# A change to a kernel

A Trainium2 kernel in raw Bass. Each change is traced through the code before it is run; then its result is given, and at the end why.

## The inputs

From the reference program:

~~~python
D_MODEL = 1024
BATCH = 1
SEQ = 2048
DEPTH = 1
CHUNK = 64
HEAD_DIM = 64
SB_WIDTH = D_MODEL // 2
N_SB_HEADS = SB_WIDTH // HEAD_DIM
POOL_WINDOWS = (2, 4, 8, 16)
N_POOL_GROUPS = len(POOL_WINDOWS)
POOL_WIDTH = D_MODEL // 2
POOL_GROUP_DIM = POOL_WIDTH // N_POOL_GROUPS
N_BRANCHES = 2
MIX_PROJ_WIDTH = 3 * SB_WIDTH + POOL_WIDTH + N_BRANCHES * D_MODEL
Q_BLOCK = 128
N_EXPERT_GROUPS = 4
EXPERTS_PER_GROUP = 8
N_EXPERTS = N_EXPERT_GROUPS * EXPERTS_PER_GROUP
TOP_K_INNER = 2
D_EXPERT = D_MODEL // 2
MOE_BLOCK = 256
N_MOD = 6
EPS = 1e-6
kernel_name = 'hybrid_stickbreak_pool_hmoe_block'
_drawn_inputs = setup_inputs
def setup_inputs(seed: int = 0) -> dict:
    key = jax.random.key(seed)
    ks = jax.random.split(key, 20)
    f32 = jnp.float32
    def nrm(k, shape, scale):
        return jax.random.normal(k, shape, f32) * scale
    L = DEPTH
    return {
        'x': nrm(ks[0], (BATCH, SEQ, D_MODEL), 1.0),
        'c': nrm(ks[1], (BATCH, D_MODEL), 1.0),
        'norm1_g': 1.0 + nrm(ks[2], (L, D_MODEL), 0.05),
        'norm2_g': 1.0 + nrm(ks[3], (L, D_MODEL), 0.05),
        'w_ada': nrm(ks[4], (L, D_MODEL, N_MOD * D_MODEL), 0.5 * D_MODEL ** -0.5),
        'b_ada': nrm(ks[5], (L, N_MOD * D_MODEL), 0.01),
        'w_in': nrm(ks[6], (L, D_MODEL, MIX_PROJ_WIDTH), D_MODEL ** -0.5),
        'pool_w': nrm(ks[7], (L, N_POOL_GROUPS, POOL_GROUP_DIM, POOL_GROUP_DIM), POOL_GROUP_DIM ** -0.5),
        'pool_scale': 1.0 + nrm(ks[8], (L, POOL_WIDTH), 0.1),
        'w_branch_sb': nrm(ks[9], (L, SB_WIDTH, D_MODEL), SB_WIDTH ** -0.5),
        'w_branch_pool': nrm(ks[10], (L, POOL_WIDTH, D_MODEL), POOL_WIDTH ** -0.5),
        'w_out': nrm(ks[11], (L, D_MODEL, D_MODEL), D_MODEL ** -0.5),
        'w_route_group': nrm(ks[12], (L, D_MODEL, N_EXPERT_GROUPS), D_MODEL ** -0.5),
        'b_route_group': nrm(ks[13], (L, N_EXPERT_GROUPS), 0.01),
        'w_route_expert': nrm(ks[14], (L, N_EXPERT_GROUPS, D_MODEL, EXPERTS_PER_GROUP), D_MODEL ** -0.5),
        'b_route_expert': nrm(ks[15], (L, N_EXPERT_GROUPS, EXPERTS_PER_GROUP), 0.01),
        'w_exp_gate': nrm(ks[16], (L, N_EXPERTS, D_MODEL, D_EXPERT), D_MODEL ** -0.5),
        'w_exp_up': nrm(ks[17], (L, N_EXPERTS, D_MODEL, D_EXPERT), D_MODEL ** -0.5),
        'w_exp_down': nrm(ks[18], (L, N_EXPERTS, D_EXPERT, D_MODEL), D_EXPERT ** -0.5),
        'norm_f_g': 1.0 + nrm(ks[19], (D_MODEL,), 0.05),
    }
def setup_inputs(seed=0):
    import zlib
    import numpy as np
    out = dict(_drawn_inputs(seed))
    spreads = {}
    factors = {'norm1_g': 4.256,
     'norm2_g': 3.151,
     'b_ada': 4.518,
     'pool_scale': 3.355,
     'b_route_group': 8.0,
     'b_route_expert': 8.0}
    for name, (base, spread) in spreads.items():
        noise = np.random.default_rng([zlib.crc32(name.encode()), seed]).standard_normal(out[name].shape)
        drawn = base * np.exp(spread * noise) if base else spread * noise
        out[name] = __import__('jax').numpy.asarray(drawn.astype(out[name].dtype))
    for name, factor in factors.items():
        out[name] = (out[name] * factor).astype(out[name].dtype)
    return out
~~~

## The kernel

This version passes the check below. Parts that the changes do not touch are left out, as marked.

~~~python
from contextlib import ExitStack
import concourse.bass as bass
from concourse import mybir
ALU = mybir.AluOpType
ACT = mybir.ActivationFunctionType
AX_X = mybir.AxisListType.X
F32 = mybir.dt.float32
I32 = mybir.dt.int32
U32 = mybir.dt.uint32
F32R = mybir.dt.float32r
ds = bass.ds
P = 128
SEQ, D = 2048, 1024
KD = D // P
TILES = SEQ // P
BANK = 512
HD = 64
SBW = D // 2
PAIRS = SBW // P
POOLW = D // 2
GROUPS = 4
WINDOWS = (2, 4, 8, 16)
PAD = 16
EPS = 1e-6
EG, EPG = 4, 8
NE = EG * EPG
F = D // 2
KF = F // P
BLOCKS = 2 * SEQ // P + NE
K_OFF, V_OFF, P_OFF, GS_OFF, GP_OFF = SBW, 2 * SBW, 3 * SBW, 3 * SBW + POOLW, 3 * SBW + POOLW + D
class Scope:
    numbers = []
    def __init__(self, nc, stack, tag):
        self.nc, self.stack, self.tag = nc, stack, tag
    def sb(self, name, shape, dt=F32):
        return self.stack.enter_context(self.nc.sbuf_tensor(f"{self.tag}_{name}", shape, dt))
    def ps(self, name, shape, dt=F32):
        return self.stack.enter_context(self.nc.psum_tensor(f"{self.tag}_{name}", shape, dt))
    def sem(self, name):
        handle = self.stack.enter_context(self.nc.semaphore(f"{self.tag}_{name}"))
        self.numbers.append(handle.num)
        return handle
    def sems(self, name, n):
        return [self.sem(f"{name}{k}") for k in range(n)]
# ... lines 45 to 50 left out
        def _(pool):
            pool.sem_clear(range(first, end))
# ... lines 53 to 55 left out
        filled, cut, ints, floats = s.sem("filled"), s.sem("cut"), s.sem("ints"), s.sem("floats")
        iota_i = s.sb("iota_i", [P, P], I32)
        block = stack.enter_context(nc.Block())
# ... lines 59 to 79 left out
def modulation_phase(nc, ins, mod1, mod2, gate2):
    SLOTS_W, N = 3, 6 * D // BANK
    with ExitStack() as stack:
# ... lines 83 to 89 left out
        w_loaded = s.sems("w_loaded", SLOTS_W)
# ... lines 91 to 94 left out
        block = stack.enter_context(nc.Block())
        @block.sync
        def _(sp):
            sp.dma_start(c_col[:], ins["c"][0].rearrange("(p k) -> p k", k=KD)).then_inc(c_loaded, 16)
            sp.dma_start(mod1[:], ins["b_ada"][0:1, 0:2 * D].partition_broadcast(P)).then_inc(b_loaded, 16)
            sp.dma_start(mod2[:], ins["b_ada"][0:1, 2 * D:5 * D].partition_broadcast(P)).then_inc(b_loaded, 16)
            sp.dma_start(gate2[:], ins["b_ada"][0:1, 5 * D:].partition_broadcast(P)).then_inc(b_loaded, 16)
            with sp.Fori(0, N // SLOTS_W) as i:
                for u in range(SLOTS_W):
                    sp.wait_ge(product_done, i * SLOTS_W + u + 1)
                    sp.dma_start(w[:, u], w_ada[:, :, ds(i * (SLOTS_W * BANK) + u * BANK, BANK)]).then_inc(w_loaded[u], 16)
        @block.scalar
        def _(act):
            act.dma_start(g[:, 0], ins["norm1_g"][0:1].partition_broadcast(P)).then_inc(g_loaded, 16)
            act.dma_start(g[:, 1], ins["norm2_g"][0:1].partition_broadcast(P)).then_inc(g_loaded, 16)
            act.wait_ge(c_loaded, 16)
            act.activation(c_sig[:], c_col[:], ACT.Sigmoid).then_inc(sig_done, 1)
        @block.tensor
        def _(pe):
            pe.sem_inc(product_done, SLOTS_W)
            pe.wait_ge(wide_done, KD)
            with pe.Fori(0, N // SLOTS_W) as i:
                for u in range(SLOTS_W):
                    pe.wait_ge(w_loaded[u], i * 16 + 16)
                    pe.wait_ge(added, i * SLOTS_W + u + 1)
                    for k in range(KD):
                        mm = pe.matmul(out[:, u], c_wide[:, k], w[:, u, k], start=(k == 0), stop=(k == KD - 1))
                    mm.then_inc(product_done, 1)
        @block.vector
        def _(dve):
            dve.sem_inc(added, SLOTS_W)
            dve.memset(ones[:], 1.0).then_inc(ones_set, 1)
            dve.wait_ge(sig_done, 1)
            dve.tensor_tensor(c_act[:], c_col[:], c_sig[:], ALU.mult).then_inc(act_done, 1)
            dve.wait_ge(ones_set, 1)
            dve.wait_ge(act_done, 1)
            for k in range(KD):
                dve.tensor_scalar(c_wide[:, k], ones[:], c_act[:, k:k + 1], None, ALU.mult).then_inc(wide_done, 1)
            dve.wait_ge(b_loaded, 48)
            for n in range(N):
                dve.wait_ge(product_done, SLOTS_W + n + 1)
                out_row, at = (mod1, 0) if n * BANK < 2 * D else (mod2, 2 * D) if n * BANK < 5 * D else (gate2, 5 * D)
                part = out_row[:, n * BANK - at:(n + 1) * BANK - at]
                dve.tensor_tensor(part, part, out[:, n % SLOTS_W], ALU.add).then_inc(added, 1)
            dve.wait_ge(added, SLOTS_W + N)
            dve.wait_ge(g_loaded, 32)
# ... lines 141 to 209 stand in the diff
    RING = 3
    steps = []
    for q in range(TILES):
        for k in range(q, TILES, CHUNK):
            steps.append((q, k, min(CHUNK, TILES - k), k == q, k + CHUNK >= TILES))
    N = len(steps)
    PIECES = CHUNKS * KD
    last_step = {q: n for n, (q, _, _, _, last) in enumerate(steps) if last}
    PIECES_AT = (24, 27, 30)
    with ExitStack() as stack:
        s = Scope(nc, stack, "att")
        PARTS = ("high", "low")
        raw = s.sb("raw", [P, KD, P])
        w = [s.sb(f"w_{part}", [P, 3, KD, P], F32R) for part in PARTS]
        piece = [s.sb(f"piece_{part}", [P, RING, BANK], F32R) for part in PARTS]
        q_sides = [s.sb(f"q_sides{h}", [P, SEQ], F32R) for h in range(2)]
        k_twice = [s.sb(f"k_twice{h}", [P, SEQ], F32R) for h in range(2)]
        k_low = s.sb("k_low", [P, SEQ], F32R)
        vT = s.sb("vT", [P, SEQ + 1])
# ... lines 229 to 234 left out
        z = s.ps("z", [P, 4, BANK])
        turned = s.ps("turned", [P, 2, BANK])
        acc = s.ps("acc", [P, 2, BANK])
        banks = ((z[:, 0], z[:, 1], z[:, 2]), (z[:, 3], turned[:, 0], turned[:, 1]))
        w0_loaded, w_high, w_low, v_pad = s.sem("w0_loaded"), s.sem("w_high"), s.sem("w_low"), s.sem("v_pad")
        piece_high, piece_low, piece_used = s.sem("piece_high"), s.sem("piece_low"), s.sem("piece_used")
# ... lines 241 to 243 left out
        turn_done, prodT_done, pv_done = s.sem("turn_done"), s.sem("prodT_done"), s.sem("pv_done")
        o_done, o_stored = s.sem("o_done"), s.sems("o_stored", 2)
        w_in = ins["w_in"][0].rearrange("(k p) n -> p k n", p=P)
        block = stack.enter_context(nc.Block())
        def at(g, n, h):
            return g * (2 * N) + (2 * n + h + 1)
        def side(h, other=False):
            a = HD * (1 - h if other else h)
            return slice(a, a + HD)
# ... lines 253 to 265 left out
        def _(pe):
            pe.sem_inc(piece_used, RING)
            pe.wait_ge(v_pad, 1)
            with pe.Fori(0, PAIRS) as g:
                pe.wait_ge(w_low, g * 3 + 3)
                def turn_dv(c):
# ... lines 272 to 274 left out
                    for t in range(CHUNK):
                        mm = pe.transpose(acc[:, c % 2, t * P:(t + 1) * P], dvT[:, c % 2, t * P:(t + 1) * P], const["ident"][:])
                    mm.then_inc(dv_turned, 1)
                for c in range(CHUNKS):
# ... lines 279 to 281 left out
                    for k in range(KD):
                        n = c * KD + k
                        pe.wait_ge(piece_low, g * PIECES + (n + 1))
                        for j in range(3):
                            for a, b in ((0, 0), (0, 1), (1, 0)):
                                mm = pe.matmul(banks[c % 2][j], w[a][:, j, k], piece[b][:, n % RING],
# ... lines 288 to 402 left out
        def _(dve):
            def low(out, source, high):
                return dve.tensor_tensor(out, source, high.bitcast(F32), ALU.subtract)
# ... lines 406 to 408 left out
            def take(g, c):
                tokens = slice(c * BANK, (c + 1) * BANK)
# ... lines 411 to 428 left out
            for j in range(3):
                dve.wait_ge(w_high, j + 1)
                low(w[1][:, j], raw[:], w[0][:, j]).then_inc(w_low, 1)
            for n in range(RING):
                split_piece(0, n)
            with dve.Fori(0, PAIRS) as g:
                projections(dve, g, split_piece, take)
                step_v(g, CHUNKS - 1)
                dve.wait_ge(dv_turned, g * CHUNKS + CHUNKS)
# ... lines 438 to 441 left out
                for n, (q, k, m, first, last) in enumerate(steps):
# ... lines 443 to 445 left out
                    for h in range(2):
                        dve.wait_ge(stay_done, at(g, n, h))
                        if n >= 2:
                            dve.wait_ge(turn_done, at(g, n - 2, h))
# ... lines 450 to 455 left out
                        dve.tensor_tensor_scan(prod[:, h, n % 2, 0:m * P], stay[:, h, n % 2, 0:m * P], mask, start,
                                               ALU.mult, ALU.max).then_inc(prod_done, 1)
# ... lines 458 to 463 left out
        @block.sync
        def _(sp):
            sp.sem_inc(o_stored[0], 16)
            sp.sem_inc(o_stored[1], 16)
            with sp.Fori(0, PAIRS) as g:
                for q in range(TILES):
                    sp.wait_ge(o_done, g * TILES + (q + 2))
# ... lines 471 to 585 stand in the diff
    with ExitStack() as stack:
        s = Scope(nc, stack, "mix")
        PARTS = ("high", "low")
        raw_g, raw_b = s.sb("raw_g", [P, 2, KD, P]), s.sb("raw_b", [P, 2, KS, P])
        wg = [[s.sb(f"wg{j}_{part}", [P, KD, P], F32R) for part in PARTS] for j in range(2)]
        wb = [[s.sb(f"wb{j}_{part}", [P, KS, P], F32R) for part in PARTS] for j in range(2)]
        o, op = s.sb("o", [P, 2, SBW]), s.sb("op", [P, 2, BANK])
        hTb = [s.sb(f"hT_{part}", [P, KD, BANK], F32R) for part in PARTS]
        oT = [s.sb(f"oT_{part}", [P, KS, BANK], F32R) for part in PARTS]
        opT = [s.sb(f"opT_{part}", [P, KS, BANK], F32R) for part in PARTS]
        gate, part = s.sb("gate", [P, 2, BANK]), s.sb("part", [P, 2, BANK])
        mT = s.sb("mT", [P, BANK])
        gate_ps, branch_ps, turned = s.ps("gate_ps", [P, 2, BANK]), s.ps("branch_ps", [P, 2, BANK]), s.ps("turned", [P, 2, BANK])
        w_loaded, o_loaded, op_loaded, stored = s.sems("w_loaded", 2), s.sems("o_loaded", 2), s.sems("op_loaded", 2), s.sem("stored")
        w_high, wg_low, w_low = s.sem("w_high"), s.sem("wg_low"), s.sem("w_low")
        hT_high, hT_low, oT_high, oT_low = s.sem("hT_high"), s.sem("hT_low"), s.sem("oT_high"), s.sem("oT_low")
        opT_high, opT_low = s.sem("opT_high"), s.sem("opT_low")
        turn_done, gate_mm, branch_mm = s.sem("turn_done"), s.sem("gate_mm"), s.sem("branch_mm")
        gate_done, part_done, mT_done = s.sem("gate_done"), s.sem("part_done"), s.sem("mT_done")
        w_in = ins["w_in"][0].rearrange("(k p) n -> p k n", p=P)
        w_sb = ins["w_branch_sb"][0].rearrange("(k p) n -> p k n", p=P)
        w_pl = ins["w_branch_pool"][0].rearrange("(k p) n -> p k n", p=P)
        block = stack.enter_context(nc.Block())
        @block.sync
        def _(sp):
            with sp.Fori(0, NB) as b:
                with sp.Fori(0, KD) as d:
                    for j, (off, wbr) in enumerate(((GS_OFF, w_sb), (GP_OFF, w_pl))):
                        sp.wait_ge(w_low, b * UNITS + 2 * d + (j + 1))
                        sp.dma_start(raw_g[:, j], w_in[:, :, ds(d * P + off, P)]).then_inc(w_loaded[j], 16)
                        sp.dma_start(raw_b[:, j], wbr[:, :, ds(d * P, P)]).then_inc(w_loaded[j], 16)
        @block.gpsimd
        def _(pool):
            with pool.Fori(0, NB) as b:
                for t in range(TB):
                    pool.wait_ge(turn_done, b * TB + (t + 1))
                    pool.dma_start(o[:, t % 2], o_dram[ds(b * BANK + t * P, P), :]).then_inc(o_loaded[t % 2], 16)
                for k in range(KS):
                    pool.wait_ge(opT_low, b * KS + (k + 1))
                    pool.dma_start(op[:, k % 2], opT_dram[k * P:(k + 1) * P, ds(b * BANK, BANK)]).then_inc(op_loaded[k % 2], 16)
        @block.tensor
        def _(pe):
            def product(to, w, x, blocks, before=None):
                for k in range(blocks):
# ... lines 630 to 633 left out
                    mm = pe.matmul(to, w[1][:, k], x[0][:, k], start=False, stop=(k == blocks - 1))
# ... lines 635 to 650 left out
            def turn(b):
                for t in range(TB):
                    pe.wait_ge(o_loaded[t % 2], b * (8 * TB) + 16 * (t // 2 + 1))
                    if t >= 2:
                        pe.wait_ge(oT_low, b * TB + (t - 1))
                    for k in range(KS):
                        mm = pe.transpose(turned[:, t % 2, k * P:(k + 1) * P], o[:, t % 2, k * P:(k + 1) * P], const["ident"][:])
                    mm.then_inc(turn_done, 1)
# ... lines 659 to 664 left out
        def all_units(eng, split_hT, start, unit, split, finish, hT_before):
            def tokens(b, more):
# ... lines 667 to 713 left out
            def finish(b, d):
                act.wait_ge(mT_done, b * KD + d + 2)
                act.dma_start(mT_dram[ds(d * P, P) if not isinstance(d, int) else slice(d * P, (d + 1) * P), ds(b * BANK, BANK)],
                              mT[:]).then_inc(stored, 16)
# ... lines 718 to 725 left out
            def low(out, source, high, done):
                dve.tensor_tensor(out, source, high.bitcast(F32), ALU.subtract).then_inc(done, 1)
# ... lines 728 to 765 left out
        PARTS = ("high", "low")
# ... lines 767 to 771 left out
        hT = [s.sb(f"hT{u}", [P, KD, P]) for u in range(2)]
        wr = s.sb("wr", [P, KD, EG + NE])
        bias = s.sb("bias", [P, EG + NE])
        junk = s.sb("junk", [P, D])
        ssq, rms, rstd = s.sb("ssq", [P, 2]), s.sb("rms", [P, 2]), s.sb("rstd", [P, 2])
        proj = s.ps("proj", [P, 2, D])
        turned = s.ps("turned", [P, KD * P])
        routed = s.ps("routed", [P, 2, BANK])
        w_loaded, m_loaded, x_loaded, wr_loaded = s.sems("w_loaded", 2), s.sems("m_loaded", 2), s.sems("x_loaded", 2), s.sem("wr_loaded")
        w_high, w_low, m_high, m_low = s.sem("w_high"), s.sem("w_low"), s.sem("m_high"), s.sem("m_low")
        x2_stored, h_stored = s.sems("x2_stored", 2), s.sems("h_stored", 2)
        proj_done, gate_done, x2_done = s.sem("proj_done"), s.sem("gate_done"), s.sem("x2_done")
        ssq_done, rms_done, rstd_done, h_done = s.sem("ssq_done"), s.sem("rms_done"), s.sem("rstd_done"), s.sem("h_done")
        normed, turn_done, hT_done, route_done, logits_done = (s.sem("normed"), s.sem("turn_done"), s.sem("hT_done"),
                                                               s.sem("route_done"), s.sem("logits_done"))
        gate1, shift, scale = mod2[:, 0:D], mod2[:, D:2 * D], mod2[:, 2 * D:3 * D]
        w_out = ins["w_out"][0].rearrange("(k p) n -> p k n", p=P)
        merged = mT_dram.rearrange("(k p) t -> p k t", p=P)
        block = stack.enter_context(nc.Block())
        @block.gpsimd
        def _(pool):
            def load(i, u):
                pool.wait_ge(m_low, 2 * i + (u + 1))
                pool.dma_start(raw_m[:, u], merged[:, :, ds(i * (2 * P) + u * P, P)]).then_inc(m_loaded[u], 16)
                pool.wait_ge(normed, 2 * i + (u + 1))
                pool.wait_ge(x2_stored[u], i * 16 + 16)
                pool.dma_start(x[:, u], ins["x"][0, ds(i * (2 * P) + u * P, P), :]).then_inc(x_loaded[u], 16)
            with pool.Fori(0, TILES // 2) as i:
                for u in range(2):
                    load(i, u)
# ... lines 802 to 838 left out
            def turn(i, u):
                pe.wait_ge(h_done, 2 * i + (u + 1))
                pe.wait_ge(hT_done, 2 * i + (u + 1))
                for k in range(KD):
                    mm = pe.transpose(turned[:, k * P:(k + 1) * P], h[:, u, k * P:(k + 1) * P], const["ident"][:])
                mm.then_inc(turn_done, 1)
# ... lines 845 to 872 left out
            def square(i, u):
                act.wait_ge(x2_done, 2 * i + (u + 2))
                act.activation(junk[:], x[:, u], ACT.Square, accum_out=ssq[:, u:u + 1]).then_inc(ssq_done, 1)
                act.wait_ge(ssq_done, 2 * i + (u + 1))
                act.activation(rms[:, u:u + 1], ssq[:, u:u + 1], ACT.Sqrt, bias=const["eps"][:],
                               scale=1.0 / D).then_inc(rms_done, 1)
# ... lines 879 to 908 left out
            def low(out, source, high, done):
                dve.tensor_tensor(out, source, high.bitcast(F32), ALU.subtract).then_inc(done, 1)
# ... lines 911 to 929 left out
            def take(i, u):
                dve.wait_ge(route_done, 2 * i + (u + 3))
                dve.tensor_tensor(logits[:, ds(2 * i + u, 1), :].rearrange("p a n -> p (a n)"), routed[:, u, 0:EG + NE],
                                  bias[:], ALU.add).then_inc(logits_done, 1)
# ... lines 934 to 984 left out
        filled, end, base = s.sb("filled", [P, NE]), s.sb("end", [P, NE]), s.sb("base", [P, NE])
# ... lines 986 to 993 left out
        done, exp_done, weight_done, ranked, rows_found = (s.sem("done"), s.sem("exp_done"), s.sem("weight_done"),
                                                           s.sem("ranked"), s.sem("rows_found"))
        at = {}
        count = [0]
        block = stack.enter_context(nc.Block())
# ... lines 999 to 1085 left out
        def _(act):
            act.wait_ge(done, at["group_gap"])
            act.activation(tmp4[:], tmp4[:], ACT.Exp).then_inc(exp_done, 1)
            act.wait_ge(done, at["best_gap"])
            act.activation(gap[:], gap[:], ACT.Sigmoid).then_inc(weight_done, 1)
# ... lines 1091 to 1102 left out
def experts_phase(nc, ins, const, gate2, tables, h2_dram, y_dram):
    ZERO_COLS = 256
    HALF = KD * F // 2
    PIECES = 6
# ... lines 1107 to 1110 left out
        raw = s.sb("raw", [P, PIECES, HALF])
        high, low = s.sb("high", [P, PIECES, HALF], F32R), s.sb("low", [P, PIECES, HALF], F32R)
        row = [s.sb(f"row{u}", [P, 1], U32) for u in range(2)]
        h = [s.sb(f"h{u}", [P, D]) for u in range(2)]
        hT = [[s.sb(f"hT{u}_{part}", [P, KD, P], F32R) for part in ("high", "low")] for u in range(2)]
        sig, gated, act_h = s.sb("sig", [P, F]), s.sb("gated", [P, F]), s.sb("act_h", [P, F])
        act_hT = [s.sb(f"act_hT_{part}", [P, KF, P], F32R) for part in ("high", "low")]
# ... lines 1118 to 1120 left out
        turned = s.ps("turned", [P, KD * P])
# ... lines 1122 to 1124 left out
        h_loaded, stored = s.sems("h_loaded", 2), s.sems("stored", 2)
        raw_loaded, high_done, low_done = s.sems("raw_loaded", PIECES), s.sems("high_done", PIECES), s.sems("low_done", PIECES)
        turn_done, hT_high, hT_low = s.sem("turn_done"), s.sem("hT_high"), s.sem("hT_low")
# ... lines 1128 to 1135 left out
        source = (w_gate, w_gate, w_up, w_up, w_down, w_down)
        block = stack.enter_context(nc.Block())
# ... lines 1138 to 1161 left out
            def work(n, u, i, first, last):
                load(n, DOWN)
                if not last:
                    load(n + 2, GATE + UP)
# ... lines 1166 to 1189 left out
            def work(n, u, i, first, last):
                if not first:
                    split_down(n - 1)
                if not last:
                    gather(n + 2, u, i + 1)
                    with pool.If(is_new(pool, n + 1)):
                        split_low(pool, UP[1], ordinal(pool, n + 1))
# ... lines 1197 to 1222 left out
            def turn(n, u, i):
                pe.wait_ge(h_loaded[u], 16 * i + 16)
                pe.wait_ge(hT_low, n + 1)
                for k in range(KD):
                    mm = pe.transpose(turned[:, k * P:(k + 1) * P], h[u][:].rearrange("p (c k) -> p k c", k=KD)[:, k],
                                      const["ident"][:])
                mm.then_inc(turn_done, 1)
# ... lines 1230 to 1292 left out
            def store(n, u):
                act.wait_ge(y_done, n + 2)
                act.dma_start(y_dram[ds(n * P, P), :], y[:, u]).then_inc(stored[u], 16)
# ... lines 1296 to 1337 left out
            def take(n, u, i):
                dve.wait_ge(down_done, n + 3)
                dve.wait_ge(stored[u], 16 * i + 16)
                dve.tensor_tensor(y[:, u], down[:], gate2[:], ALU.mult).then_inc(y_done, 1)
# ... lines 1342 to 1374 left out
def final_phase(nc, ins, const, weight, slot, x2_dram, y_dram, out):
    with ExitStack() as stack:
        s = Scope(nc, stack, "fin")
        B = 3
# ... lines 1379 to 1381 left out
        g, junk = s.sb("g", [P, D]), s.sb("junk", [P, D])
        ssq, rms, rstd = s.sb("ssq", [P, TILES]), s.sb("rms", [P, TILES]), s.sb("rstd", [P, TILES])
        x_loaded, y_loaded, g_loaded, stored = s.sems("x_loaded", B), s.sems("y_loaded", B), s.sem("g_loaded"), s.sems("stored", B)
        first_done, sum_done, x3_done, ssq_done = s.sem("first_done"), s.sem("sum_done"), s.sem("x3_done"), s.sem("ssq_done")
        rms_done, rstd_done, res_done = s.sem("rms_done"), s.sem("rstd_done"), s.sem("res_done")
        block = stack.enter_context(nc.Block())
        @block.gpsimd
        def _(pool):
            for t in range(TILES):
                if t >= B:
                    pool.wait_ge(x3_done, t - B + 1)
                for j, y in enumerate((ya, yb)):
                    pool.indirect_dma_start(y[t % B][:], None, y_dram,
                                            bass.IndirectOffsetOnAxis(ap=slot[:, j, t:t + 1], axis=0)).then_inc(y_loaded[t % B], 16)
# ... lines 1396 to 1409 left out
        def _(act):
# ... lines 1411 to 1414 left out
            for t in range(TILES):
# ... lines 1416 to 1420 left out
                act.activation(rms[:, t:t + 1], ssq[:, t:t + 1], ACT.Sqrt, bias=const["eps"][:],
                               scale=1.0 / D).then_inc(rms_done, 1)
        @block.vector
        def _(dve):
            def combine(t):
                u = t % B
                dve.wait_ge(first_done, t + 1)
                dve.scalar_tensor_tensor(yb[u][:], yb[u][:], weight[:, 1, t:t + 1], ya[u][:], ALU.mult, ALU.add).then_inc(sum_done, 1)
                dve.wait_ge(sum_done, t + 1)
                dve.wait_ge(x_loaded[u], 16 * (t // B + 1))
                dve.tensor_tensor(x[:, u], x[:, u], yb[u][:], ALU.add).then_inc(x3_done, 1)
            def normalise(t):
                u = t % B
                dve.wait_ge(rms_done, t + 1)
                dve.reciprocal(rstd[:, t:t + 1], rms[:, t:t + 1]).then_inc(rstd_done, 1)
                dve.wait_ge(rstd_done, t + 1)
                if t >= B:
                    dve.wait_ge(stored[u], 16 * (t // B))
                dve.scalar_tensor_tensor(res[:, u], x[:, u], rstd[:, t:t + 1], g[:], ALU.mult, ALU.mult).then_inc(res_done, 1)
# ... lines 1440 to 1445 left out
def hybrid_layer_kernel(nc, ins, out):
    Scope.numbers = []
    o_dram = nc.dram_tensor("o_rows", [SEQ, SBW], F32, kind="Internal").ap()
    opT_dram = nc.dram_tensor("opT_rows", [POOLW, SEQ], F32, kind="Internal").ap()
    mT_dram = nc.dram_tensor("mT_rows", [D, SEQ], F32, kind="Internal").ap()
    x2_dram = nc.dram_tensor("x2_rows", [SEQ, D], F32, kind="Internal").ap()
    h2_dram = nc.dram_tensor("h2_rows", [SEQ, D], F32, kind="Internal").ap()
    y_dram = nc.dram_tensor("y_rows", [(BLOCKS + 1) * P, D], F32, kind="Internal").ap()
    with ExitStack() as stack:
        s = Scope(nc, stack, "all")
        const = {
            "ident": s.sb("ident", [P, P]),
            "before": s.sb("before", [P, P]), "ones": s.sb("ones", [P, P]), "causal": s.sb("causal", [P, BANK]),
            "eps": s.sb("eps", [P, 1]), "iota": s.sb("iota", [P, P]), "rows": s.sb("rows", [P, TILES], U32),
        }
        gate2 = s.sb("gate2", [P, D])
        w_loaded = s.sem("w_loaded")
        Scope.numbers = []
        logits = s.sb("logits", [P, TILES, EG + NE])
        weight, slot = s.sb("weight", [P, 2, TILES]), s.sb("slot", [P, 2, TILES], U32)
        constants_phase(nc, const)
        with nc.sbuf_tensor("mod2", [P, 3 * D], F32) as mod2:
# ... lines 1468 to 1477 stand in the diff
                  for name, n in (("expert", BLOCKS + 1), ("new", BLOCKS + 1), ("ordinal", BLOCKS + 1), ("blocks", 2))}
        tables["rows"] = s.sb("slot_rows", [P, BLOCKS + 1], U32)
        dispatch_phase(nc, const, logits, weight, slot, tables)
        experts_phase(nc, ins, const, gate2, tables, h2_dram, y_dram)
        final_phase(nc, ins, const, weight, slot, x2_dram, y_dram, out)
_INS = ["x", "c", "norm1_g", "norm2_g", "w_ada", "b_ada", "w_in", "pool_w", "pool_scale", "w_branch_sb",
        "w_branch_pool", "w_out", "w_route_group", "b_route_group", "w_route_expert", "b_route_expert",
        "w_exp_gate", "w_exp_up", "w_exp_down", "norm_f_g"]
def kernel(**inputs):
# ... lines 1487 to 1490 left out
    arrays, ins = {}, {}
    for name in _INS:
# ... lines 1493 to 1497 left out
        ins[name] = nc.dram_tensor(f"in_{name}", a.shape, mybir.dt.from_np(a.dtype), kind="ExternalInput").ap()
    out = nc.dram_tensor("out_rows", (1, SEQ, D), F32, kind="ExternalOutput").ap()
# ... lines 1500 to 1502 left out
~~~

## The check

Each version is built for the chip and then run in the instruction-level simulator with its race detector on. The run must end, and the outputs must be finite and agree with the reference within bounds. A version can fail by a data race, a semaphore race, a deadlock, NaN or inf, wrong values, a read of memory that it has not written, or a refusal by the build. The simulator fills memory that was never written with NaN and refuses most reads of bytes that still belong to an earlier tile. The race detector takes semaphore waits and drains, with what follows from them, as order. Queue order serves between TensorE's matmuls and transposes, except in the row-tile case below; on another engine it does not order a compute instruction's write after an earlier compute instruction's read, whatever the distance. It also counts as data races, when nothing orders them, two engines on one PSUM bank and 32-partition quadrant, reads included; two matmuls from different row tiles of one tiling mode into one bank and quadrant; and two Pool instructions in which different Q7 cores both read or both write the same 16 partitions, the cores being counted from each operand's start partition. A wait on an engine's compute instruction covers its earlier compute instructions. Most reads of SBUF or PSUM bytes last written under another tensor's name are refused, padding included.

## Change 1, to the kernel above

~~~diff
--- before.py
+++ after.py
@@ -141,69 +141,222 @@
             for j, scale in enumerate((mod1[:, D:2 * D], mod2[:, 2 * D:3 * D])):
                 dve.scalar_tensor_tensor(scale, scale, 1.0, g[:, j], ALU.add, ALU.mult).then_inc(act_done, 1)
             dve.wait_ge(act_done, 3)
-def norm1_phase(nc, ins, const, mod1, hT):
+def front_phase(nc, ins, const, mod1, hT, opT_dram):
+    CHUNKS, TC = SEQ // BANK, BANK // P
+    RING = 3
+    L = BANK + PAD
     with ExitStack() as stack:
-        s = Scope(nc, stack, "n1")
+        s = Scope(nc, stack, "fr")
+        PARTS = ("high", "low")
         x, h = s.sb("x", [P, 2, D]), s.sb("h", [P, 2, D])
         junk = s.sb("junk", [P, D])
         ssq, rms, rstd = s.sb("ssq", [P, 2]), s.sb("rms", [P, 2]), s.sb("rstd", [P, 2])
-        turned = s.ps("turned", [P, 2, KD * P])
-        x_loaded = s.sems("x_loaded", 2)
-        ssq_done, rms_done, rstd_done = s.sem("ssq_done"), s.sem("rms_done"), s.sem("rstd_done")
-        scaled, turn_done, hT_done = s.sem("scaled"), s.sem("turn_done"), s.sem("hT_done")
-        h_done = s.sem("h_done")
+        raw = s.sb("raw", [P, 2, KD, P])
+        w = [s.sb(f"w_{part}", [P, GROUPS, KD, P], F32R) for part in PARTS]
+        w2, p_scale = s.sb("w2", [P, GROUPS, P]), s.sb("p_scale", [P, GROUPS])
+        piece = [s.sb(f"piece_{part}", [P, RING, BANK], F32R) for part in PARTS]
+        pT = s.sb("pT", [P, 2, GROUPS, L])
+        sums, mean, inv = s.sb("sums", [P, 2, L]), s.sb("mean", [P, 2, BANK]), s.sb("inv", [P, PAD])
+        opT = s.sb("opT", [P, 2, BANK])
+        turned = s.ps("turned", [P, KD * P])
+        proj, mapped = s.ps("proj", [P, GROUPS, BANK]), s.ps("mapped", [P, 2, BANK])
+        x_loaded, raw_loaded, small_loaded, stored = s.sems("x_loaded", 2), s.sems("raw_loaded", 2), s.sem("small_loaded"), s.sems("stored", 2)
+        ssq_done, rms_done, rstd_done, scaled, h_done = (s.sem("ssq_done"), s.sem("rms_done"), s.sem("rstd_done"),
+                                                         s.sem("scaled"), s.sem("h_done"))
+        turn_done, hT_done, w_high, w_low = s.sem("turn_done"), s.sem("hT_done"), s.sem("w_high"), s.sem("w_low")
+        piece_high, piece_low, piece_used = s.sem("piece_high"), s.sem("piece_low"), s.sem("piece_used")
+        pT_done, filled, sums_done, mean_done = s.sem("pT_done"), s.sem("filled"), s.sem("sums_done"), s.sem("mean_done")
+        map_done, opT_done = s.sem("map_done"), s.sem("opT_done")
         shift, scale = mod1[:, 0:D], mod1[:, D:2 * D]
+        w_in = ins["w_in"][0].rearrange("(k p) n -> p k n", p=P)
         block = stack.enter_context(nc.Block())
+        def schedule(norm=None, project=None, pool=None, project_end=None, pool_end=None):
+            for i in range(CHUNKS + 2):
+                for q in range(TC):
+                    if i < CHUNKS and norm:
+                        norm(i * TC + q)
+                    if 0 <= i - 1 < CHUNKS and project:
+                        project(i - 1, q)
+                    if 0 <= i - 2 < CHUNKS and pool:
+                        pool(i - 2, q)
+                if 0 <= i - 1 < CHUNKS and project_end:
+                    project_end(i - 1)
+                if 0 <= i - 2 < CHUNKS and pool_end:
+                    pool_end(i - 2)
+        def behind(work):
+            return {"pool": lambda i, q: work(i, q - 2) if q >= 2 else None,
+                    "pool_end": lambda i: [work(i, g) for g in (GROUPS - 2, GROUPS - 1)]}
+        def tokens(i):
+            c = CHUNKS - 1 - i
+            return slice(c * BANK, (c + 1) * BANK)
         @block.sync
         def _(sp):
-            with sp.Fori(0, TILES // 2) as i:
-                for u in range(2):
-                    sp.wait_ge(scaled, 2 * i + u + 1)
-                    sp.dma_start(x[:, u], ins["x"][0, ds(i * (2 * P) + u * P, P), :]).then_inc(x_loaded[u], 16)
+            def load_x(n):
+                if n >= 2:
+                    sp.wait_ge(scaled, n - 1)
+                t = TILES - 1 - n
+                sp.dma_start(x[:, n % 2], ins["x"][0, t * P:(t + 1) * P, :]).then_inc(x_loaded[n % 2], 16)
+                if n < GROUPS:
+                    if n >= 2:
+                        sp.wait_ge(w_low, n - 1)
+                    sp.dma_start(raw[:, n % 2], w_in[:, :, P_OFF + n * P:P_OFF + (n + 1) * P]).then_inc(raw_loaded[n % 2], 16)
+                if n == GROUPS:
+                    sp.dma_start(w2[:], ins["pool_w"][0].rearrange("g c n -> c g n")).then_inc(small_loaded, 16)
+                    sp.dma_start(p_scale[:], ins["pool_scale"][0].rearrange("(g p) -> p g", p=P),
+                                 allow_slow_non_contiguous=True).then_inc(small_loaded, 16)
+            def store(i, g):
+                n = i * GROUPS + g
+                sp.wait_ge(opT_done, n + 1)
+                sp.dma_start(opT_dram[g * P:(g + 1) * P, tokens(i)], opT[:, n % 2]).then_inc(stored[n % 2], 16)
+            load_x(0)
+            load_x(1)
+            schedule(norm=lambda n: load_x(n + 2) if n + 2 < TILES else None, **behind(store))
+            for u in range(2):
+                sp.wait_ge(stored[u], 8 * CHUNKS * GROUPS)
+        @block.tensor
+        def _(pe):
+            def turn(n):
+                pe.wait_ge(h_done, n + 1)
+                if n:
+                    pe.wait_ge(hT_done, n)
+                for k in range(KD):
+                    mm = pe.transpose(turned[:, k * P:(k + 1) * P], h[:, n % 2, k * P:(k + 1) * P], const["ident"][:])
+                mm.then_inc(turn_done, 1)
+            def project(i, q):
+                if i == 0 and q == 0:
+                    pe.wait_ge(w_low, GROUPS)
+                if i and q == 0:
+                    pe.wait_ge(pT_done, i * (GROUPS + 1) - 1)
+                for k in (2 * q, 2 * q + 1):
+                    n = i * KD + k
+                    pe.wait_ge(piece_low, n + 1)
+                    for g in range(GROUPS):
+                        for a, b in ((0, 0), (0, 1), (1, 0)):
+                            mm = pe.matmul(proj[:, g], w[a][:, g, k], piece[b][:, n % RING],
+                                           start=(k == 0 and a + b == 0), stop=(k == KD - 1 and a == 1))
+                    mm.then_inc(piece_used, 1)
+            def pool(i, q):
+                if q:
+                    map_group(i, q - 1)
+            def map_group(i, g):
+                n = i * GROUPS + g
+                if n == 0:
+                    pe.wait_ge(small_loaded, 32)
+                pe.wait_ge(mean_done, n + 1)
+                if n >= 2:
+                    pe.wait_ge(opT_done, n - 1)
+                pe.matmul(mapped[:, n % 2], w2[:, g], mean[:, n % 2], start=True, stop=True).then_inc(map_done, 1)
+            schedule(norm=turn, project=project, pool=pool, pool_end=lambda i: map_group(i, GROUPS - 1))
         @block.scalar
         def _(act):
-            def square(i, u):
-                act.wait_ge(x_loaded[u], i * 16 + 16)
-                act.activation(junk[:], x[:, u], ACT.Square, accum_out=ssq[:, u:u + 1]).then_inc(ssq_done, 1)
-                act.wait_ge(ssq_done, 2 * i + u + 1)
-                act.activation(rms[:, u:u + 1], ssq[:, u:u + 1], ACT.Sqrt, bias=const["eps"][:],
+            def square(n):
+                act.wait_ge(x_loaded[n % 2], 16 * (n // 2 + 1))
+                if n >= 2:
+                    act.wait_ge(rstd_done, n - 1)
+                act.activation(junk[:], x[:, n % 2], ACT.Square, accum_out=ssq[:, n % 2:n % 2 + 1]).then_inc(ssq_done, 1)
+                act.wait_ge(ssq_done, n + 1)
+                act.activation(rms[:, n % 2:n % 2 + 1], ssq[:, n % 2:n % 2 + 1], ACT.Sqrt, bias=const["eps"][:],
                                scale=1.0 / D).then_inc(rms_done, 1)
-            def evacuate(i, u):
-                act.wait_ge(turn_done, 2 * i + (u + 3))
-                act.copy(hT[:, :, ds(i * (2 * P) + u * P, P)], turned[:, u].rearrange("p (k t) -> p k t", k=KD)).then_inc(hT_done, 1)
-            act.sem_inc(hT_done, 2)
-            square(0, 0)
-            with act.Fori(0, TILES // 2 - 1) as i:
-                square(i, 1)
-                evacuate(i, 0)
-                square(i + 1, 0)
-                evacuate(i, 1)
-            square(TILES // 2 - 1, 1)
-            evacuate(TILES // 2 - 1, 0)
-            evacuate(TILES // 2 - 1, 1)
-            act.wait_ge(hT_done, 2 + TILES)
+            def norm(n):
+                if n + 1 < TILES:
+                    square(n + 1)
+                if n < GROUPS:
+                    act.wait_ge(raw_loaded[n % 2], 16 * (n // 2 + 1))
+                    act.copy(w[0][:, n], raw[:, n % 2]).then_inc(w_high, 1)
+                t = TILES - 1 - n
+                act.wait_ge(turn_done, n + 1)
+                act.copy(hT[:, :, t * P:(t + 1) * P], turned[:].rearrange("p (k t) -> p k t", k=KD)).then_inc(hT_done, 1)
+            def project(i, q):
+                act.wait_ge(hT_done, (i + 1) * TC)
+                for k in (2 * q, 2 * q + 1):
+                    n = i * KD + k
+                    if n >= RING:
+                        act.wait_ge(piece_used, n - RING + 1)
+                    act.copy(piece[0][:, n % RING], hT[:, k, tokens(i)]).then_inc(piece_high, 1)
+            def take(i):
+                act.wait_ge(piece_used, (i + 1) * KD)
+                if i >= 2:
+                    act.wait_ge(mean_done, (i - 1) * GROUPS)
+                for g in range(GROUPS):
+                    act.copy(pT[:, i % 2, g, 0:BANK], proj[:, g]).then_inc(pT_done, 1)
+                if i:
+                    act.wait_ge(pT_done, i * (GROUPS + 1) - 1)
+                    act.copy(pT[:, i % 2, :, BANK:L], pT[:, 1 - i % 2, :, 0:PAD]).then_inc(pT_done, 1)
+            def finish(i, g):
+                n = i * GROUPS + g
+                if n == 0:
+                    act.wait_ge(small_loaded, 32)
+                if n >= 2:
+                    act.wait_ge(stored[n % 2], 16 * (n // 2))
+                act.wait_ge(map_done, n + 1)
+                act.mul(opT[:, n % 2], mapped[:, n % 2], p_scale[:, g:g + 1]).then_inc(opT_done, 1)
+            square(0)
+            schedule(norm=norm, project=project, project_end=take, **behind(finish))
+            act.wait_ge(hT_done, TILES)
+        @block.gpsimd
+        def _(pool):
+            pool.memset(pT[:, 0, :, BANK:L], 0.0).then_inc(filled, 1)
+            for j in range(PAD):
+                pool.memset(inv[:, j:j + 1], 1.0 / (PAD - j)).then_inc(filled, 1)
         @block.vector
         def _(dve):
-            dve.sem_inc(scaled, 2)
-            with dve.Fori(0, TILES // 2) as i:
-                for u in range(2):
-                    dve.wait_ge(rms_done, 2 * i + u + 1)
-                    dve.reciprocal(rstd[:, u:u + 1], rms[:, u:u + 1]).then_inc(rstd_done, 1)
-                    dve.wait_ge(rstd_done, 2 * i + u + 1)
-                    dve.wait_ge(turn_done, 2 * i + u + 1)
-                    dve.scalar_tensor_tensor(h[:, u], x[:, u], rstd[:, u:u + 1], scale, ALU.mult, ALU.mult).then_inc(scaled, 1)
-                    dve.wait_ge(scaled, 2 * i + (u + 3))
-                    dve.tensor_tensor(h[:, u], h[:, u], shift, ALU.add).then_inc(h_done, 1)
-        @block.tensor
-        def _(pe):
-            pe.sem_inc(turn_done, 2)
-            with pe.Fori(0, TILES // 2) as i:
-                for u in range(2):
-                    pe.wait_ge(h_done, 2 * i + u + 1)
-                    pe.wait_ge(hT_done, 2 * i + u + 1)
-                    for k in range(KD):
-                        mm = pe.transpose(turned[:, u, k * P:(k + 1) * P], h[:, u, k * P:(k + 1) * P], const["ident"][:])
-                    mm.then_inc(turn_done, 1)
+            done = 0
+            def chained(ins_):
+                nonlocal done
+                done += 1
+                ins_.then_inc(sums_done, 1)
+                dve.wait_ge(sums_done, done)
+            def low(out, source, high, sem):
+                dve.tensor_tensor(out, source, high.bitcast(F32), ALU.subtract).then_inc(sem, 1)
+            def norm(n):
+                u = n % 2
+                dve.wait_ge(rms_done, n + 1)
+                dve.reciprocal(rstd[:, u:u + 1], rms[:, u:u + 1]).then_inc(rstd_done, 1)
+                dve.wait_ge(rstd_done, n + 1)
+                if n >= 2:
+                    dve.wait_ge(turn_done, n - 1)
+                dve.scalar_tensor_tensor(h[:, u], x[:, u], rstd[:, u:u + 1], scale, ALU.mult, ALU.mult).then_inc(scaled, 1)
+                dve.wait_ge(scaled, n + 1)
+                dve.tensor_tensor(h[:, u], h[:, u], shift, ALU.add).then_inc(h_done, 1)
+            def norm_ahead(n):
+                if n + 1 < TILES:
+                    norm(n + 1)
+                if n < GROUPS:
+                    dve.wait_ge(w_high, n + 1)
+                    low(w[1][:, n], raw[:, n % 2], w[0][:, n], w_low)
+            def project(i, q):
+                for k in (2 * q, 2 * q + 1):
+                    n = i * KD + k
+                    dve.wait_ge(piece_high, n + 1)
+                    low(piece[1][:, n % RING], hT[:, k, tokens(i)], piece[0][:, n % RING], piece_low)
+            def means(i, g):
+                n = i * GROUPS + g
+                width = WINDOWS[g]
+                if n == 0:
+                    dve.wait_ge(filled, 1 + PAD)
+                if g == 0:
+                    dve.wait_ge(pT_done, (i + 1) * (GROUPS + 1) - 1)
+                if n:
+                    dve.wait_ge(mean_done, n)
+                p = pT[:, i % 2, g]
+                src, length = p, L
+                for level in range(g + 1):
+                    out = sums[:, level % 2]
+                    length -= 1 << level
+                    chained(dve.tensor_tensor(out[:, 0:length], src[:, 0:length], src[:, 1 << level:length + (1 << level)], ALU.add))
+                    src = out
+                if n >= 2:
+                    dve.wait_ge(map_done, n - 1)
+                m = mean[:, n % 2]
+                whole = BANK - (width - 1 if i == 0 else 0)
+                op = dve.scalar_tensor_tensor(m[:, 0:whole], src[:, 0:whole], 1.0 / width, p[:, 0:whole], ALU.mult, ALU.subtract)
+                if i == 0:
+                    chained(op)
+                    chained(dve.tensor_tensor(m[:, whole:BANK], src[:, whole:BANK], inv[:, PAD - (width - 1):PAD], ALU.mult))
+                    op = dve.tensor_tensor(m[:, whole:BANK], m[:, whole:BANK], p[:, whole:BANK], ALU.subtract)
+                op.then_inc(mean_done, 1)
+            norm(0)
+            schedule(norm=norm_ahead, project=project, pool=means)
 def attention_phase(nc, ins, const, hT, o_dram, w_loaded):
     CHUNK = BANK // P
     CHUNKS = SEQ // BANK
@@ -471,115 +624,6 @@
                     sp.dma_start(o_dram[q * P:(q + 1) * P, ds(g * P, P)], o[:, q % 2]).then_inc(o_stored[q % 2], 16)
             for u in range(2):
                 sp.wait_ge(o_stored[u], 16 + 8 * TILES * PAIRS)
-def pool_phase(nc, ins, const, hT, opT_dram):
-    L = SEQ + PAD
-    CH = SEQ // BANK
-    with ExitStack() as stack:
-        s = Scope(nc, stack, "pool")
-        w = s.sb("w", [P, 2, KD, P])
-        w2 = s.sb("w2", [P, GROUPS, P])
-        p_scale = s.sb("p_scale", [P, GROUPS])
-        pT = s.sb("pT", [P, 2, L])
-        sums = s.sb("sums", [P, 2, L])
-        mean = s.sb("mean", [P, 2, SEQ])
-        inv = s.sb("inv", [P, PAD])
-        opT = s.sb("opT", [P, SEQ])
-        proj, mapped = s.ps("proj", [P, 4, BANK]), s.ps("mapped", [P, 4, BANK])
-        w_loaded, small_loaded, filled = s.sems("w_loaded", 2), s.sem("small_loaded"), s.sem("filled")
-        proj_done, pT_done, dve_done = s.sem("proj_done"), s.sem("pT_done"), s.sem("dve_done")
-        mean_done, map_done, opT_done, stored = s.sem("mean_done"), s.sem("map_done"), s.sem("opT_done"), s.sem("stored")
-        w_in = ins["w_in"][0].rearrange("(k p) n -> p k n", p=P)
-        block = stack.enter_context(nc.Block())
-        @block.sync
-        def _(sp):
-            sp.dma_start(w2[:], ins["pool_w"][0].rearrange("g c n -> c g n")).then_inc(small_loaded, 16)
-            sp.dma_start(p_scale[:], ins["pool_scale"][0].rearrange("(g p) -> p g", p=P), allow_slow_non_contiguous=True).then_inc(small_loaded, 16)
-            for g in range(GROUPS):
-                if g >= 2:
-                    sp.wait_ge(proj_done, CH * (g - 1))
-                sp.dma_start(w[:, g % 2], w_in[:, :, P_OFF + g * P:P_OFF + (g + 1) * P]).then_inc(w_loaded[g % 2], 16)
-            for g in range(GROUPS):
-                sp.wait_ge(opT_done, CH * (g + 1))
-                sp.dma_start(opT_dram[g * P:(g + 1) * P, :], opT[:]).then_inc(stored, 16)
-            sp.wait_ge(stored, 16 * GROUPS)
-        @block.tensor
-        def _(pe):
-            def project(g):
-                pe.wait_ge(w_loaded[g % 2], 16 * (g // 2 + 1))
-                for c in range(CH):
-                    if g:
-                        pe.wait_ge(pT_done, CH * (g - 1) + c + 1)
-                    for k in range(KD):
-                        mm = pe.matmul(proj[:, c], w[:, g % 2, k], hT[:, k, c * BANK:(c + 1) * BANK],
-                                       start=(k == 0), stop=(k == KD - 1))
-                    mm.then_inc(proj_done, 1)
-            def map_group(g):
-                if g == 0:
-                    pe.wait_ge(small_loaded, 32)
-                pe.wait_ge(mean_done, g + 1)
-                for c in range(CH):
-                    if g:
-                        pe.wait_ge(opT_done, CH * (g - 1) + c + 1)
-                    pe.matmul(mapped[:, c], w2[:, g], mean[:, g % 2, c * BANK:(c + 1) * BANK],
-                              start=True, stop=True).then_inc(map_done, 1)
-            for g in range(GROUPS):
-                project(g)
-                if g:
-                    map_group(g - 1)
-            map_group(GROUPS - 1)
-        @block.scalar
-        def _(act):
-            def take(g):
-                for c in range(CH):
-                    act.wait_ge(proj_done, CH * g + c + 1)
-                    if g >= 2:
-                        act.wait_ge(mean_done, g - 1)
-                    act.copy(pT[:, g % 2, c * BANK:(c + 1) * BANK], proj[:, c]).then_inc(pT_done, 1)
-            def finish(g):
-                if g == 0:
-                    act.wait_ge(small_loaded, 32)
-                else:
-                    act.wait_ge(stored, 16 * g)
-                for c in range(CH):
-                    act.wait_ge(map_done, CH * g + c + 1)
-                    act.mul(opT[:, c * BANK:(c + 1) * BANK], mapped[:, c], p_scale[:, g:g + 1]).then_inc(opT_done, 1)
-            for g in range(GROUPS):
-                take(g)
-                if g:
-                    finish(g - 1)
-            finish(GROUPS - 1)
-        @block.gpsimd
-        def _(pool):
-            for b in (pT, sums):
-                for u in range(2):
-                    pool.memset(b[:, u, SEQ:L], 0.0).then_inc(filled, 1)
-            for j in range(PAD):
-                pool.memset(inv[:, j:j + 1], 1.0 / (PAD - j)).then_inc(filled, 1)
-        @block.vector
-        def _(dve):
-            done = 0
-            def chained(ins_):
-                nonlocal done
-                done += 1
-                ins_.then_inc(dve_done, 1)
-                dve.wait_ge(dve_done, done)
-            dve.wait_ge(filled, 4 + PAD)
-            for g, width in enumerate(WINDOWS):
-                dve.wait_ge(pT_done, CH * (g + 1))
-                p = pT[:, g % 2]
-                src = p
-                for level in range(g + 1):
-                    out = sums[:, level % 2]
-                    chained(dve.tensor_tensor(out[:, 0:SEQ], src[:, 0:SEQ], src[:, 1 << level:SEQ + (1 << level)], ALU.add))
-                    src = out
-                if g >= 2:
-                    dve.wait_ge(map_done, CH * (g - 1))
-                m, tail = mean[:, g % 2], width - 1
-                chained(dve.scalar_tensor_tensor(m[:, 0:SEQ - tail], src[:, 0:SEQ - tail], 1.0 / width,
-                                                 p[:, 0:SEQ - tail], ALU.mult, ALU.subtract))
-                chained(dve.tensor_tensor(m[:, SEQ - tail:SEQ], src[:, SEQ - tail:SEQ], inv[:, PAD - tail:PAD], ALU.mult))
-                dve.tensor_tensor(m[:, SEQ - tail:SEQ], m[:, SEQ - tail:SEQ], p[:, SEQ - tail:SEQ],
-                                  ALU.subtract).then_inc(mean_done, 1)
 def branches_phase(nc, ins, const, hT, o_dram, opT_dram, mT_dram):
     NB, TB, KS = SEQ // BANK, BANK // P, SBW // P
     UNITS = 2 * KD
@@ -1468,10 +1512,9 @@
             with nc.sbuf_tensor("hT", [P, KD, SEQ], F32) as hT:
                 with nc.sbuf_tensor("mod1", [P, 2 * D], F32) as mod1:
                     modulation_phase(nc, ins, mod1, mod2, gate2)
-                    norm1_phase(nc, ins, const, mod1, hT)
+                    front_phase(nc, ins, const, mod1, hT, opT_dram)
                 attention_phase(nc, ins, const, hT, o_dram, w_loaded)
                 clear_phase(nc)
-                pool_phase(nc, ins, const, hT, opT_dram)
                 branches_phase(nc, ins, const, hT, o_dram, opT_dram, mT_dram)
             output_phase(nc, ins, const, mod2, logits, mT_dram, x2_dram, h2_dram)
         tables = {name: s.sb(f"block_{name}", [P, n], I32)
~~~

### Trace

1. Hunks in order.
   - `norm1_phase` is replaced by `front_phase`, unrolled, tiles 15 down to 0. It adds pool weights in F32R pairs, `piece` ring 3, `pT`, `sums`, `mean`, `opT` double slots, and new semaphores.
   - PSUM is `turned` (2 banks), `proj` (4), `mapped` (2).
   - `pool_phase` goes away.
   - The caller passes `opT_dram` to `front_phase` and drops `pool_phase`. `clear_phase` stays before branches.

2. Space.
   - PSUM: 2+4+2 = 8 banks, exactly full.
   - SBUF, new scope in KiB: x 8, h 8, junk 4, raw 8, w 32, w2 2, piece 12, pT 16.5, sums 4.1, mean 4, opT 4, about 103.
   - Around it: hT 64, mod2 12, mod1 8, gate2 4, constants and logits about 7, near 198 in all. The Trainium skill gives about 208 usable. About 10 KiB remain.

3. Loads.
   - `load_x(n)` waits `scaled >= n-1`, so tile n-2 has been read by DVE. DVE had waited `rms_done`, so ACT's square is covered too.
   - For n=2 the values are `scaled` 1 and `w_low` 1. Raw slot 0 was read by ACT (`w_high`) and then DVE (`w_low`). Both are ordered.
   - Each `x_loaded[u]` and `raw_loaded[u]` has one DMA in flight. The last tile, n=15, waits for `x_loaded[1]` 128, which is eight loads.

4. Normalisation.
   - Can ACT overwrite `ssq[:, n%2]` while its own Sqrt of n-2 reads it? `act.wait_ge(rstd_done, n - 1)` follows DVE's `rms_done` wait, so that Sqrt is done. `junk` rewrites are separated by the `ssq_done` wait.
   - `rstd` rewritten at n follows the `scaled` wait in norm(n-2).
   - `h[:, n%2]` waits `turn_done >= n-1`. PE rewrites `turned` only after `hT_done >= n`. All close.

5. Weights and pieces.
   - The copy into F32R and the subtraction through `high.bitcast(F32)` are legal SBUF operands. PE waits `w_low` 4.
   - Piece n: ACT waits `hT_done (i+1)*4`. With t=15-n, tiles n=0..3 are t=15..12, which is chunk 3 = `tokens(0)`.
   - Slot reuse waits `piece_used >= n-2`, meaning piece n-3 has been consumed. DVE's write to `piece[1]` inherits this through `piece_high`. PE had waited `piece_low`, so DVE's earlier read of `piece[0]` is also ordered.
   - `start` is true once per bank, at k=0 with (0,0). `stop` is at k=7 with a=1. Each group g has its own bank, so no accumulation group clears another's bits.

6. `pT_done` counts: take(0) gives 4, take(1) reaches 9, take(2) 14, take(3) 19, matching `(i+1)*5-1`.
   - In take(1), the carry waits for 4 and reads buffer 0 columns 0:16, which are chunk 3's first tokens. They become chunk 2's halo.
   - Buffer 0's first halo is the Pool memset. DVE waits `filled` 17 = 1+16.
   - take(2) rewrites buffer 0, which take(1)'s carry read on the same ACT queue. Is that write after read ordered? `mean_done` 4 only covers means(0), which waited for `pT_done` 4, so it does not cover the carry (number 9). take(2) also waits `piece_used` 24, however. PE's `project(2, 0)` first waited `pT_done` 2*5-1 = 9. That includes the carry, so the order holds. For take(3) the same wait is 14.
   - PE's overwrite of `proj` is closed by the same line.

7. Window arithmetic.
   - L=528. Lengths after the levels are 527, 525, 521, 513. The reads end at 528, 527, 525, 521. Each lies within what was written, and 513 covers 512.
   - For i=0 and width 16, `whole` is 497 and the `inv` slice 1:16 holds 1/15 down to 1/1, which matches the valid counts. Later chunks have a full halo and use 1/width.
   - Each level is chained, and the next means waits `mean_done n` before it rewrites `sums`. `mean[n%2]` waits `map_done n-1`, so matmul n-2 has read it. The i=0 in-place tail is chained before its subtract.

8. Map, scale, store.
   - `mapped[n%2]` waits `opT_done n-1`. ACT's `opT[n%2]` waits `stored[n%2] >= 16*(n//2)`. For n=2 that is 16, and for n=15 it is 112.
   - The final wait is 8*4*4 = 128 = 8 stores x 16.
   - `small_loaded` 32 needs both DMAs and guards both `w2` on PE and `p_scale` on ACT.

9. Cycles between queues.
   - At s=0, q=0: ACT square(1), then DVE norm(1), while PE turn(0) needs only norm(0), issued before the schedule. No cycle.
   - Middle trip, s=2, q=2: SP load_x(12) needs `scaled` 11, from DVE norm(10) at q=1. PE turn(10) needs `h_done` 11, from the same norm. DVE means(0,2) needs map_done 1, done by PE at q=1. PE map(0,1) needs mean_done 2. ACT finish(0,0) needs map_done 1, and SP then stores.
   - Would the ring of 3 stall two pieces per q? The second piece, 8i+2q+1, needs piece 8i+2q-2, from the previous q. It does not stall.
   - End of s=2: ACT take(1) needs `piece_used` 16, from PE project(1,3). Before that PE's last wait on ACT is `opT_done` for map(0,q-1) with n<2, none. In later stages map(i,2) needs finish(i,0), done at q=2. PE's pool_end map(i,3) needs finish(i,1), done at q=3.
   - ACT finish(i,2) needs store(i,0), issued at q=2. finish(i,3) needs store(i,1), issued at q=3.
   - Last stage, s=5: only maps and stores remain, with the same offsets.

10. Phase exit.
    - The last `hT` copies are awaited by ACT. The last means is awaited by PE, the last map by ACT, the last scaling by SP, and the stores by their semaphores. The waits removed with `pool_phase` belonged to its own buffers.
    - `hT` and `opT_dram` are thus complete before attention and branches.
    - The lines of `clear_phase` that choose the range are left out. The printed handles register through `Scope.sem` as before.

11. Values. The pool projection moves from plain F32 to three F32R products, dropping only low x low. This is a small loss, with a possible effect on near-tied routing.

12. Nothing found fails. The riskiest access is take(i) overwriting the `pT` columns that the previous carry read on ACT. `pe.wait_ge(pT_done, i * (GROUPS + 1) - 1)` together with ACT's `piece_used` wait closes it. Remaining doubt is in rounding and the unprinted allocation lines. The forecast is a pass.

Verdict before the run: it passes the check (chance of passing: 86 in 100).

### Result

The version passed the check.

## Why change 1 passed

A near version failed with a data race:

~~~text
RaceCondition: Single-core race (core 0)
WRITE(fr_sums) without proper synchronization with prior op READ(fr_sums) which is DVE instruction #129, but this WRITE is only synchronized with DVE instructions through #128.
Prior Instruction I-1464 : DVE TensorScalarPtr wait:S[fr_map_done]>=5 out=[dt.float32@fr_mean_set:[[1024, 128], [1, 512]]] in=[dt.float32@fr_sums_set:[[1056, 128], [1, 512]], 0.125, dt.float32@fr_pT_set+3168:[[4224, 128], [1, 512]]] op0=AluOpType.mult reverse0=False op1=AluOpType.subtract reverse1=False apply_transpose=False is_tensor_scalar_addr=False is_scalar_tensor_tensor=True is_tensor_tensor_scan=False negate_second_output=False  update:S[fr_mean_done]++1
[cut]
~~~

From that version to this one:

~~~diff
--- before.py
+++ after.py
@@ -337,4 +337,6 @@
                 if g == 0:
                     dve.wait_ge(pT_done, (i + 1) * (GROUPS + 1) - 1)
+                if n:
+                    dve.wait_ge(mean_done, n)
                 p = pT[:, i % 2, g]
                 src, length = p, L
~~~

The easiest place to break is the reuse of `sums` between groups. After chunk 0 (i >= 1), the last reader of `sums` is the unchained `scalar_tensor_tensor` that increments only `mean_done`. The next group's first add writes `sums[:, 0]`. `if n: dve.wait_ge(mean_done, n)` orders that write after the read.

The near version lacks only this wait. Its message names the read: scale 0.125 is width 8, g=2, and `fr_map_done>=5` gives n=6, so i=1. Three levels end in `sums[:, 0]`. The writer, cut from the message, is likely the first add of n=7. DVE is synchronised only through #128, and the read is #129.

Earlier pairs were covered otherwise. At i=0 the prefix op is chained and the final subtract reads only `m` and `p`. Between means(1,0), (1,1) and (1,2), `norm` waits on DVE's own later `rstd_done`. Before n=7, `norm_ahead(15)` runs no norm.

The deciding rule is the check's: outside TensorE, queue order does not order a compute instruction's write after an earlier compute instruction's read. The removed `pool_phase` chained its last `sums` reader. The Trainium skill's VectorE page measures same-engine read after write, not this direction. A chip run of the race is not run.

The trace in hindsight. The forecast was right. Step 7 decided it: "the next means waits `mean_done n` before it rewrites `sums`" is the near version's missing line, though step 12 named the `pT` carry as riskiest.

Two statements in step 9 are false. "PE's last wait on ACT is `opT_done` for map(0,q-1) with n<2, none": before `project(1, 3)`, `turn(11)` also waits `hT_done` 11. ACT supplies that at q=2, so no cycle follows. "Last stage, s=5: only maps and stores remain": DVE's means for i=3 and ACT's `finish` run there too.

Step 10 left `clear_phase`'s unprinted range open, and step 11 left rounding open. The result settles both for this check, along with the build's space.

To carry over. When a phase is restructured so that a VectorE scratch buffer is reused across unrolled groups, find the last reader of each slot and a completion wait between it and the next write, including stages where interleaved work that supplied such a wait has run out.
